# A change to a kernel

A Trainium2 kernel in raw Bass for eight cores. Each change is traced through the code before it is run; then its result is given, and at the end why.

## The inputs

From the reference program:

~~~python
D_MODEL = 1024
BATCH = 1
SEQ = 1024
DEPTH = 1
CHUNK = 64
Q_BLOCK = 128
MEM_LEN = 256
POOL_WIDTH = D_MODEL
POOL_WINDOWS = (2, 4, 8, 16)
POOL_GROUPS = len(POOL_WINDOWS)
POOL_GROUP_DIM = POOL_WIDTH // POOL_GROUPS
DIFF_HEADS = 8
DIFF_HEAD_DIM = 64
DIFF_WIDTH = DIFF_HEADS * 2 * DIFF_HEAD_DIM
LAMBDA_INIT_BASE = 0.8
LAMBDA_INIT_AMP = 0.6
LAMBDA_INIT_RATE = 0.3
REL_BUCKETS = 32
REL_MAX_DIST = 128
CROSS_HEADS = 4
CROSS_HEAD_DIM = D_MODEL // CROSS_HEADS
D_FF = 4 * D_MODEL
IN_WIDTH = POOL_WIDTH + 3 * DIFF_WIDTH
EPS = 1e-6
NEG_INF = -1e30
kernel_name = "hybrid_pool_diffattn_gated_encoder"
_drawn_inputs = setup_inputs
def setup_inputs(seed: int = 0) -> dict:
    key = jax.random.key(seed)
    ks = jax.random.split(key, 32)
    f32 = jnp.float32
    def nrm(k, shape, fan_in):
        return jax.random.normal(k, shape, f32) * (fan_in ** -0.5)
    def gain(k, shape):
        return 1.0 + 0.05 * jax.random.normal(k, shape, f32)
    L = DEPTH
    return {
        "x": jax.random.normal(ks[0], (BATCH, SEQ, D_MODEL), f32),
        "mem": jax.random.normal(ks[1], (BATCH, MEM_LEN, D_MODEL), f32),
        "norm_mix_g": gain(ks[2], (L, D_MODEL)),
        "w_in": nrm(ks[3], (L, D_MODEL, IN_WIDTH), D_MODEL),
        "w_pool_group": nrm(ks[4], (L, POOL_GROUPS, POOL_GROUP_DIM, POOL_GROUP_DIM), POOL_GROUP_DIM),
        "pool_scale": gain(ks[5], (L, POOL_WIDTH)),
        "w_a_proj": nrm(ks[6], (L, POOL_WIDTH, D_MODEL), POOL_WIDTH),
        "lambda_q1": 0.1 * jax.random.normal(ks[7], (L, DIFF_HEAD_DIM), f32),
        "lambda_k1": 0.1 * jax.random.normal(ks[8], (L, DIFF_HEAD_DIM), f32),
        "lambda_q2": 0.1 * jax.random.normal(ks[9], (L, DIFF_HEAD_DIM), f32),
        "lambda_k2": 0.1 * jax.random.normal(ks[10], (L, DIFF_HEAD_DIM), f32),
        "subln_g": gain(ks[11], (L, 2 * DIFF_HEAD_DIM)),
        "rel_bias": 0.1 * jax.random.normal(ks[12], (REL_BUCKETS, DIFF_HEADS), f32),
        "w_b_proj": nrm(ks[13], (L, DIFF_WIDTH, D_MODEL), DIFF_WIDTH),
        "w_gate": nrm(ks[14], (L, D_MODEL, 2 * D_MODEL), D_MODEL),
        "b_gate": 0.01 * jax.random.normal(ks[15], (L, 2 * D_MODEL), f32),
        "w_out": nrm(ks[16], (L, D_MODEL, D_MODEL), D_MODEL),
        "norm_cross_g": gain(ks[17], (L, D_MODEL)),
        "norm_mem_g": gain(ks[18], (L, D_MODEL)),
        "w_cq": nrm(ks[19], (L, D_MODEL, D_MODEL), D_MODEL),
        "w_ckv": nrm(ks[20], (L, D_MODEL, 2 * D_MODEL), D_MODEL),
        "w_co": nrm(ks[21], (L, D_MODEL, D_MODEL), D_MODEL),
        "norm_mlp_g": gain(ks[22], (L, D_MODEL)),
        "w_ff1": nrm(ks[23], (L, D_MODEL, D_FF), D_MODEL),
        "w_ff2": nrm(ks[24], (L, D_FF, D_MODEL), D_FF),
        "final_norm_g": gain(ks[25], (D_MODEL,)),
    }
def setup_inputs(seed=0):
    import zlib
    import numpy as np
    out = dict(_drawn_inputs(seed))
    spreads = {}
    factors = {'lambda_k1': 200.0,
     'lambda_q2': 8.0,
     'lambda_k2': 8.0,
     'subln_g': 2.698,
     'b_gate': 8.0,
     'norm_cross_g': 8.0,
     'norm_mem_g': 8.0,
     'lambda_q1': 64.0,
     'norm_mlp_g': 6.488}
    for name, (base, spread) in spreads.items():
        noise = np.random.default_rng([zlib.crc32(name.encode()), seed]).standard_normal(out[name].shape)
        drawn = base * np.exp(spread * noise) if base else spread * noise
        out[name] = __import__('jax').numpy.asarray(drawn.astype(out[name].dtype))
    for name, factor in factors.items():
        out[name] = (out[name] * factor).astype(out[name].dtype)
    return out
~~~

## The kernel

This version passes the check below. Parts that the changes do not touch are left out, as marked.

~~~python
from contextlib import ExitStack
import numpy as np
import concourse.bass as bass
import concourse.mybir as mybir
F32 = mybir.dt.float32
F32R = mybir.dt.float32r
ALU = mybir.AluOpType
ACT = mybir.ActivationFunctionType
AX = mybir.AxisListType
CORES = 8
P = 128
S = 1024
D = 1024
KT = D // P
ST = S // P
HALF = 512
HEADS = 8
# ... lines 18 to 30 left out
KB = 1024
# ... lines 32 to 40 left out
FIRST = {}
UNIT = {}
PLAN = []
DONE = {}
NEEDS = []
FIRST_READ = {}
LAST_READ = {}
RAW = []
NATIVE = set()
SPLIT = []
# ... lines 51 to 54 left out
PAIR = [(i, 2 * part + j) for part in range(2) for i in range(2) for j in range(2)]
def _units(job, matrix, row, col, row_tiles, count, lo=0):
    FIRST.setdefault(job, len(UNITS))
    for j in range(lo, count):
        UNIT[job, j] = len(UNITS)
        UNITS.append((matrix, row + j * row_tiles * P, col, row_tiles))
def _pair(name, matrix, lo=0, hi=8):
    FIRST.setdefault((name, 0), len(UNITS))
    for i, j in PAIR[lo:hi]:
        UNIT[(name, i), j] = len(UNITS)
        UNITS.append((matrix, 2 * j * P, i * HALF, 2))
def _place(what, bank=None, high=False):
    if bank is None:
        bank = _turn[0] % 4
        _turn[0] += 1
    BANK[what] = (bank, _fills[bank], _highs[bank])
    _fills[bank] += 1
    _highs[bank] += high
def _step(*step, units=()):
    PLAN.append(step)
    DONE[step] = len(PLAN)
# ... lines 76 to 78 left out
    NEEDS.append(max([NEEDS[-1] if NEEDS else 0] + [u + 1 for u in units]))
def _transposes(*what, bank=None, high=True):
    if bank is None:
        bank = 6 + _turn[1] % 2
        _turn[1] += 1
    _place(what, bank, high)
    _step(*what)
MEM_AT = 5
POOL_AT = (1, 3)
MIX_AT = 4
def _schedule():
    def wide(job, matrix, row, col, count=4, lo=0):
        _units(job, matrix, row, col, 2, count, lo)
# ... lines 92 to 95 left out
    def gate_units(part):
        for j in range(2):
            _units(("gate", part, j), "w_gate", part % 2 * HALF + j * 2 * P, part // 2 * HALF, 2, 1)
    k_units(0)
    v_units(0)
    for i in range(2):
        wide(("q", i), "w_in", 0, D + i * HALF)
    for h in range(HEADS - 1):
# ... lines 104 to 107 left out
        if h in POOL_AT:
            for g in range(GROUPS):
                job = "u", h // 2, g
                _units(job, "w_in", h // 2 * HALF, g * CDH, 4, 1)
                NATIVE.add(FIRST[job])
# ... lines 113 to 118 stand in the diff
    def cv_units(i, lo=0, hi=4):
        wide(("cv", i), "w_ckv", 0, D + i * HALF, hi, lo)
    ck_units(0)
# ... lines 122 to 136 stand in the diff
    NATIVE.update(UNIT[("cq", 0), j] for j in range(2))
    cv_units(0, lo=2)
    cv_units(1)
    _pair("co", "w_co")
    _pair("up", "w_ff1")
    NATIVE.update(UNIT[("up", i), j] for i in range(2) for j in range(2))
    for i in range(2, D_FF // HALF):
        wide(("up", i), "w_ff1", 0, i * HALF)
    for i in range(2):
        wide(("down", i), "w_ff2", 0, i * HALF, D_FF // (2 * P))
    def ck_steps(c, lo=0, hi=2, banks=(None, None)):
        if lo == 0:
            for d in range(2):
                _place(("ck", c, d), banks[d], high=True)
        for j in range(lo, hi):
            _step("ck", c, j, units=[UNIT[("ck", c), j]])
    def linear(*job, lo=0, hi=4):
        for j in range(lo, hi):
            _step(*job, j, units=[UNIT[job, j]])
    def k_part(h, half, part):
        if part == 0:
            _place(("k", h, half), half, high=True)
        _step("k", h, half, part, units=[FIRST[("k", h)]])
    def v_job(pair, j):
        _place(("v", pair, j), 2 + j % 2 if pair == 0 else j % 2)
        _step("v", pair, j, units=[FIRST[("v", pair)], FIRST[("v", pair)] + 1])
    def gate_steps(part):
        if part % 2 == 0:
            _place(("gate", part // 2), 2)
        for j in range(2):
            _step("gate", part, j, units=[FIRST[("gate", part, j)]])
# ... lines 168 to 170 left out
    def sum_squares(half):
        _place(("x squares", half), 4)
        _step("x squares", half)
    def rstd_rows(half):
        _place(("x rows", half), 5)
# ... lines 176 to 192 left out
    _transposes("q heads", 0, bank=6)
    linear("q", 1)
    for h in range(HEADS):
        last = h == HEADS - 1
        _place(("scores", h, 0), 4)
        _step("scores", h, 0)
# ... lines 199 to 202 left out
        _place(("scores", h, 1), 4)
        _step("scores", h, 1)
        if last:
            ck_steps(0, banks=(0, 1))
# ... lines 207 to 209 left out
        for i in range(2):
            _transposes("probs", h, i, high=False)
        if last:
            ck_steps(1, hi=1, banks=(2, 3))
        else:
            k_part(h + 1, 1, 1)
        if h == MIX_AT:
            for i in range(2):
                _transposes("u cols", i)
        _place(("attend", h), 1 if last else 3)
        _step("attend", h)
        if last:
            ck_steps(1, lo=1)
        else:
            gate_steps(h)
            if h == MIX_AT:
                for i in range(2):
                    _place(("mix", i), 3 * i)
                    _step("mix", i, units=[FIRST[("mix", i)]])
            if h == 1:
                _transposes("q heads", 1, bank=7)
# ... lines 231 to 236 stand in the diff
                    if h in POOL_AT:
                        if j % 2 == 0:
                            _place(("u", h // 2, j // 2), 2 + j // 2)
                        _step("u", h // 2, j, units=[FIRST["u", h // 2, j]])
                    if h == MEM_AT and j < 2:
                        _transposes("mem", 2 + j, high=False)
                    if h == MEM_AT and j == 2:
                        for i in range(2):
                            _transposes("mixed", i)
    _turn[0] = 0
    def two(name, after={}, banks=(None, None)):
        for i in range(2):
            _place((name, i), banks[i])
        for n, (i, j) in enumerate(PAIR):
            linear(name, i, lo=j, hi=j + 1)
            if n in after:
                after[n]()
    def cv_part(i, lo, hi):
        if lo == 0:
# ... lines 256 to 277 stand in the diff
    cv_part(0, 1, 2)
    two("cq")
    _transposes("cq cols", 0)
    cv_part(0, 2, 3)
    _transposes("cq cols", 1)
    cv_part(0, 3, 4)
    for i in range(2):
        _place(("cross scores", i), 4 + i)
        _step("cross scores", i)
    _turn[0] += 2
    cv_part(1, 0, 1)
    for i in range(2):
        _transposes("cross probs", i)
    cv_part(1, 1, 2)
    for i in range(2):
        _place(("cross out", i))
    _step("cross out", 0)
    cv_part(1, 2, 3)
    _transposes("cross cols", 0)
    cv_part(1, 3, 4)
    two("co", {1: lambda: _step("cross out", 1), 2: lambda: _transposes("cross cols", 1),
               6: lambda: _transposes("h mlp", 0)}, (4, 5))
    two("up", {1: lambda: _transposes("h mlp", 1)})
    _transposes("ff", 0)
    for i in range(2, D_FF // HALF):
        _place(("up", i))
        linear("up", i)
        _transposes("ff", i - 1)
    for i in range(2):
        _place(("down", i))
        linear("down", i, lo=0, hi=4)
        if i == 0:
            _transposes("ff", D_FF // HALF - 1)
        linear("down", i, lo=4, hi=16)
# ... lines 312 to 314 left out
def _slots(pools, free, skip=()):
    used = {}
    result = []
    for u in range(len(UNITS)):
# ... lines 319 to 321 left out
        slots = [(used.get((n, slot), -1), n, slot, step) for n, (count0, count, first, last, step) in enumerate(pools)
                 if first <= u < last for slot in range(count0, count0 + count)]
        before, n, slot, step = min(slots, key=lambda s: (free(s[0]) if s[0] >= 0 else DONE[s[3]] if s[3] else -1, s[2]))
        result.append((slot, before, DONE[step] if step else 0))
        used[n, slot] = u
# ... lines 327 to 343 stand in the diff
    (19, 2, FIRST["up", 0] + 4, END, ("cross out", 1)),
    (21, 2, FIRST["up", 0] + 8, END, ("co", 1, 3)),
]
SPLIT_POOLS = [
    (0, 4, 0, END, None),
    (12, 1, FIRST["q", 0], FIRST["q", 1], None),
    (13, 1, FIRST["q", 0], FIRST["k", 1], ("k", 0, 0, 1)),
    (14, 1, FIRST["q", 0], FIRST["k", 1], ("k", 0, 1, 1)),
    (4, 4, FIRST["ck", 0], FIRST["up", 0] + 8, ("gate", HEADS - 1, 1)),
    (8, 2, FIRST["up", 0], END, ("cross scores", 1)),
    (10, 2, FIRST["up", 0], END, ("cross out", 1)),
# ... lines 355 to 358 left out
def _raw_after(before, step):
    if before in NATIVE:
        return "step", LAST_READ[before]
    return ("unit", before) if before >= 0 else ("step", step) if step else None
RAW = [(slot, _raw_after(before, step)) for slot, before, step in _slots(RAW_POOLS, _split_at)]
LOADS = [sum(RAW[v][0] == RAW[u][0] for v in range(u + 1)) for u in range(len(UNITS))]
SPLIT = [s and (s[0], LAST_READ[s[1]] if s[1] >= 0 else s[2]) for s in _slots(SPLIT_POOLS, LAST_READ.get, NATIVE)]
def high_count(u):
    by_act = u >= HIGH_ACT or HIGH_EARLY[0] <= u < HIGH_EARLY[1]
    return by_act, sum((v >= HIGH_ACT or HIGH_EARLY[0] <= v < HIGH_EARLY[1]) == by_act for v in range(u + 1)
                       if v not in NATIVE)
def build(nc, t, out):
    ctx = ExitStack()
    with ctx:
# ... lines 373 to 403 left out
        MXH = at("mix_t_hi", [P, KT, P], 112 * KB, F32R)
        MXL = at("mix_t_lo", [P, KT, P], 120 * KB, F32R)
# ... lines 406 to 412 left out
        AH = [at(f"act_t_hi_{i}", [P, KT, P], (80 + 8 * i) * KB, F32R) for i in range(2)]
        AL = [at(f"act_t_lo_{i}", [P, KT, P], (84 + 8 * i) * KB, F32R) for i in range(2)]
        NAT = [at(f"natural_{i}", [P, D], (96 + 4 * i) * KB) for i in range(2)]
# ... lines 416 to 441 left out
        UN = keep("u_natural", [P, D])
# ... lines 443 to 451 left out
        GATE = keep("gates", [P, 2 * D])
# ... lines 453 to 489 left out
        banks = [ctx.enter_context(nc.psum_tensor(f"bank{b}", [P, HALF], F32)) for b in range(4)]
# ... lines 491 to 493 left out
        def sem(name):
            return ctx.enter_context(nc.semaphore(name))
# ... lines 496 to 525 left out
        mem_lo = [sem(f"mem_lo_{i}") for i in range(2)]
# ... lines 527 to 541 left out
        head_factors = sem("head_factors")
        heads_scaled = sem("heads_scaled")
        gate_done = sem("gate_done")
        pooled = sem("pooled")
# ... lines 546 to 551 stand in the diff
        out_gained = sem("out_gained")
        edge = sem("edge")
        fix_set = sem("fix_set")
        NORMS = ["mem", "subln", "h1", "h2", "h3"]
# ... lines 556 to 560 left out
        SCALED = {n: i + 1 for i, n in enumerate([(n, i) for n in ("mixed", "h cross", "h mlp") for i in range(2)])}
        def in_sbuf(*what):
            bank, n, _ = BANK[what]
            return bank_free[bank], n + 1
        def tiles(ap):
            return ap.rearrange("p (k c) -> p k c", c=P)
        def high_taken(*what):
# ... lines 568 to 574 stand in the diff
        def mem_low(engine, waits, i):
            ks = slice(4 * i, 4 * i + 4)
            waits.wait_ge(mem_hi, i + 1)
            engine.tensor_tensor(MNL[:, ks, :], MT[:, ks, :], MNH[:, ks, :].bitcast(F32),
                                 ALU.subtract).then_inc(mem_lo[i], 1)
        @block.sync
        def _(sp):
            def load_units(lo, hi):
                for u in range(lo, hi):
# ... lines 584 to 586 left out
                    slot, after = RAW[u]
                    if after:
                        kind, n = after
# ... lines 590 to 614 left out
            for i in range(3):
                sp.wait_ge(*in_sbuf("bias rows", i))
# ... lines 617 to 620 left out
            def load_bias(h):
                if h:
                    sp.wait_ge(*in_sbuf("scores", h - 1, 1))
# ... lines 624 to 628 left out
            sp.dma_start(GATE[:], t["b_gate"][0].partition_broadcast(P)).then_inc(gate_bias_loaded, 16)
# ... lines 630 to 640 left out
            sp.wait_ge(tensor_done, DONE["a", 1, 3])
            sp.dma_start(FG[:], t["final_norm_g"].partition_broadcast(P)).then_inc(final_gain_loaded, 16)
            load_units(FIRST["cv", 0], len(UNITS))
            for i in range(2):
                sp.wait_ge(out_ready[i], 1)
                c = slice(i * HALF, (i + 1) * HALF)
                sp.dma_start(out[:, c], NAT[1][:, c]).then_inc(out_stored, 16)
            sp.wait_ge(out_stored, 32)
        @block.gpsimd
        def _(pool):
            def high_parts(lo, hi):
                for u in range(lo, hi):
# ... lines 653 to 655 left out
                    slot, after = SPLIT[u]
                    if after:
                        pool.wait_ge(tensor_done, after)
                    nc.gpsimd.tensor_scalar(WH[slot][:], WR[RAW[u][0]][:], 1.0, 1.0, ALU.mult,
                                            ALU.mult).then_inc(w_hi, 1)
# ... lines 661 to 696 left out
        def _(pe):
# ... lines 698 to 703 left out
            def wait_taken(*what):
                pe.wait_ge(*in_sbuf(*what))
# ... lines 706 to 716 left out
            def linear(job, j, u, ah, al, k0=None, last=3):
                acc = fill(job) if j == 0 else PS[BANK[job][0]]
                if u in NATIVE:
                    w = native(u)
                else:
                    wh, wl = unit(u)
                for i in range(2):
                    k = 2 * j + i
                    if u in NATIVE:
                        ins = mm(acc, T32[:, 0, k * P:(k + 1) * P], w[:, i, :], start=k == 0, stop=False)
                    else:
                        ins = product(acc, ah[:, k, :], al[:, k, :], wh[:, i, :], wl[:, i, :], j == 0 and i == 0,
                                      j == last and i == 1)
                ins.then_inc(tensor_done, 1)
# ... lines 731 to 767 left out
            def scores(h, m):
                fill(("scores", h, m))
                if m == 0:
                    for half in range(2):
                        wait_taken("k", h, half)
                    wait_taken("q heads", h // 4)
# ... lines 774 to 780 left out
            def attend(h):
# ... lines 782 to 790 left out
            def ck_job(c, lo=0, hi=2):
                accs = [fill(("ck", c, d)) if lo == 0 else PS[BANK["ck", c, d][0]] for d in range(2)]
                for j in range(lo, hi):
                    if c > 1:
                        wh, wl = unit(UNIT[("ck", c), j])
                    else:
                        w = native(UNIT[("ck", c), j])
                    for i in range(4):
                        k = 4 * j + i
                        for d in range(2):
                            n = slice(d * P, (d + 1) * P)
                            if c > 1:
                                ins = product(accs[d][:, 0:MEM], wh[:, i, n], wl[:, i, n], MNH[:, k, :], MNL[:, k, :],
                                              k == 0, k == KT - 1)
                            else:
                                ins = mm(accs[d][:, 0:MEM], w[:, i, n], MT[:, k, :], start=k == 0, stop=k == KT - 1)
                    ins.then_inc(tensor_done, 1)
# ... lines 808 to 818 left out
            def gate(part):
# ... lines 820 to 833 left out
            def two(name, a, ready, after={}):
                for n, (i, j) in enumerate(PAIR):
                    half(name, i, a, ready, lo=j, hi=j + 1)
                    if n in after:
                        after[n]()
# ... lines 839 to 878 left out
            def u_part(n):
                half, g = divmod(n, GROUPS)
                acc = fill(("u", half, g // 2)) if g % 2 == 0 else PS[BANK["u", half, g // 2][0]]
                w = native(FIRST["u", half, g])
# ... lines 883 to 888 left out
            def u_transposes(i):
                wait_taken("u", 1, i)
                columns(("u cols", i), UN[:], i)
            def mix(i):
                wait_taken("u cols", i)
                acc = fill(("mix", i))
                wh, wl = unit(FIRST["mix", i])
# ... lines 896 to 901 left out
            def mixed_transposes(i):
                wait_taken("mix", i)
                columns(("mixed", i), UN[:], i)
            for h in range(HEADS - 1):
                scores(h, 0)
                k_part(h + 1, 0, 0)
                scores(h, 1)
# ... lines 909 to 913 left out
                if h == MIX_AT:
                    for i in range(2):
                        u_transposes(i)
                attend(h)
                gate(h)
# ... lines 919 to 924 stand in the diff
                    transposes(("mem", i), [MN[m][:, k * P:(k + 1) * P] for k in (2 * i, 2 * i + 1) for m in range(2)])
                if h == MEM_AT:
                    pe.wait_ge(mem_scaled, 2)
# ... lines 928 to 940 left out
            scores(h, 0)
            gate(h)
            scores(h, 1)
            for i in range(4):
                wait_taken("mem", i)
            ck_job(0)
            for i in range(2):
                probs_transposes(h, i)
            ck_job(1, hi=1)
            attend(h)
            ck_job(1, lo=1)
            A0, A1 = (AH[0], AL[0]), (AH[1], AL[1])
            def heads_transposes(i):
                pe.wait_ge(heads_scaled, 4 * i + 4)
                flipped(("heads", i), O[:].rearrange("p h e -> p (h e)"), i)
# ... lines 956 to 978 stand in the diff
            cv_units(0, 0, 1)
            for i in range(2):
                h_transposes("h cross", "out", i)
            cv_units(0, 1, 2)
            two("cq", A1, "h cross")
            def cq_transposes(i):
                wait_taken("cq", i)
                columns(("cq cols", i), NAT[0][:], i)
            def cross_scores(i):
                acc = fill(("cross scores", i))
                wait_taken("cq cols", i)
                for cl in range(2):
                    c = 2 * i + cl
                    for d in range(2):
                        wait_taken("ck", c, d)
# ... lines 994 to 997 left out
            def cross_out(i):
                acc = fill(("cross out", i))
                wait_taken("cross probs", i)
                for m in range(2):
                    wait_taken("cv", i, m)
# ... lines 1003 to 1016 left out
            for i in range(2):
                wait_taken("cross scores", i)
# ... lines 1019 to 1028 left out
            two("co", A1, "cross cols", {1: lambda: cross_out(1), 2: lambda: cross_transposes(1),
# ... lines 1030 to 1033 left out
            two("up", A0, "h mlp", {1: lambda: h_transposes("h mlp", "co", 1)})
            ff_transposes(0)
            for i in range(2, D_FF // HALF):
                half("up", i, A0)
                ff_transposes(i - 1)
            for i in range(2):
                for j in range(16):
# ... lines 1041 to 1044 left out
                    linear(("down", i), j, FIRST["down", i] + j, FTH, FTL, last=15)
        @block.scalar
        def _(act):
            A = nc.scalar.activation
            high = HIGH_ACT
            def high_for(*step, ahead=None):
                nonlocal high
                needed = NEEDS[DONE[step] - 1]
                if ahead is None:
                    ahead = SPLIT_AHEAD.get(step[0], 2) + HIGH_AHEAD
                while high < min(len(UNITS), needed + ahead):
                    if high in NATIVE:
                        high += 1
                        continue
                    slot, after = SPLIT[high]
                    if after > DONE[step]:
                        break
                    act.wait_ge(w_loaded[RAW[high][0]], 16 * LOADS[high])
                    if after:
                        act.wait_ge(tensor_done, after)
                    A(WH[slot][:], WR[RAW[high][0]][:], ACT.Copy).then_inc(w_hi_act, 1)
# ... lines 1066 to 1072 stand in the diff
                ins.then_inc(bank_hi[BANK[what][0]], 1)
            def square(what, src, out, column, scale=1.0):
                if SQUARED[what] > 1:
                    act.wait_ge(squared, SQUARED[what] - 1)
# ... lines 1077 to 1088 left out
            def x_roots(half):
                act.wait_ge(*in_sbuf("x squares", half))
                c = slice(C_X + 4 * half, C_X + 4 * half + 4)
                A(SQR[:, c], VAR[:, c], ACT.Sqrt).then_inc(x_root, 1)
            def rstd_row(half):
                finished("x rows", half)
                A(XRSTD[:, half * HALF:(half + 1) * HALF], PS[BANK["x rows", half][0]],
                  ACT.Copy).then_inc(bank_free[BANK["x rows", half][0]], 1)
            def take(dst, *job, step, scale=1.0):
                finished(*step)
                A(dst, PS[BANK[job][0]], ACT.Copy, scale=scale).then_inc(bank_free[BANK[job][0]], 1)
# ... lines 1100 to 1104 left out
            def signal_free(ins, *what):
                ins.then_inc(bank_free[BANK[what][0]], 1)
            def v_out(pair, lo=0, hi=4):
                for j in range(lo, hi):
                    finished("v", pair, j)
# ... lines 1110 to 1115 left out
            def exp(h, m):
                act.wait_ge(*in_sbuf("scores", h, m))
# ... lines 1118 to 1125 left out
            def head_square(h):
                act.wait_ge(*in_sbuf("attend", h))
# ... lines 1128 to 1144 left out
            def early_high(lo, hi):
                for u in range(lo, hi):
                    act.wait_ge(w_loaded[RAW[u][0]], 16 * LOADS[u])
                    slot, after = SPLIT[u]
                    if after:
                        act.wait_ge(tensor_done, after)
# ... lines 1151 to 1171 left out
            def q_high(i):
# ... lines 1173 to 1178 left out
                signal_high(A(QD[DH:P, hs, 1, :], bank[DH:P], ACT.Copy), "q heads", i)
# ... lines 1180 to 1183 left out
            def mem_out(i):
                finished("mem", i)
# ... lines 1186 to 1191 left out
            def u_first(i):
                finished("u", 0, 2 * i + 1)
                bank = BANK["u", 0, i][0]
                A(UN[:, i * HALF:(i + 1) * HALF], PS[bank], ACT.Copy).then_inc(bank_free[bank], 1)
            def scaled_high(a, *what):
                if what[0] != "mixed":
                    high_for(*what)
                act.wait_ge(scaled_t, SCALED[what])
                i = what[1]
                hi, scaled = (MXH, T32E) if what[0] == "mixed" else (AH[a], T32)
                signal_high(A(hi[:, 4 * i:4 * i + 4, :], scaled[:, i, :].rearrange("p (k c) -> p k c", c=P),
                              ACT.Copy), *what)
            for h in range(HEADS - 1):
# ... lines 1205 to 1213 left out
                    for m in range(2):
                        A(MN[m][:], MN[m][:], ACT.Copy, scale=RS[:, C_MEM + m:C_MEM + m + 1]).then_inc(mem_scaled, 1)
                k_high(h + 1, 1)
                if h == MIX_AT:
# ... lines 1218 to 1223 stand in the diff
                if h == MEM_AT - 1:
                    act.wait_ge(mem_loaded, 32)
                    for i in range(2):
                        square(("mem", i), MN[i][:], MSQ[:], SS[:, C_MEM + i:C_MEM + i + 1])
# ... lines 1228 to 1232 left out
                if h in (1, 3, 5):
                    for j in range(4):
# ... lines 1235 to 1239 left out
                        if h == MEM_AT and j == 2:
                            for i in range(2):
                                scaled_high(1, "mixed", i)
# ... lines 1243 to 1245 left out
            def ck_high(c):
                finished("ck", c, 1)
                for d in range(2):
                    signal_high(A(CKH[:, 2 * c + d, :], PS[BANK["ck", c, d][0]][:, 0:MEM], ACT.Copy), "ck", c, d)
            ck_high(0)
            for i in range(2):
                probs_out(h, i)
            for i in range(2):
# ... lines 1254 to 1274 stand in the diff
                act.wait_ge(*in_sbuf(*source, i))
                square((name, i), H[:, i * HALF:(i + 1) * HALF], SQ[:], SS[:, column + i:column + i + 1])
            for i in range(2):
                h_square("h1", ("out",), C_H1, i)
# ... lines 1279 to 1281 left out
            high_for("cq", 0, 1)
            act.wait_ge(rstd_ready, NORM["h1"])
            for i in range(2):
                take(NAT[0][:, i * HALF:(i + 1) * HALF], "cq", i, step=("cq", i, 3), scale=RS[:, C_H1:C_H1 + 1])
            columns_high(AH[0][:, 0:4, :], "cq cols", 0)
            def cv_out(i):
                high_for("cv", i, 3, ahead=4)
                act.wait_ge(tensor_done, DONE["cv", i, 3])
                for m in range(2):
                    signal_high(A(CVH[:, m, i * HALF:(i + 1) * HALF], PS[BANK["cv", i, m][0]], ACT.Copy), "cv", i, m)
            columns_high(AH[0][:, 4:8, :], "cq cols", 1)
            cv_out(0)
            for i in range(2):
                high_for("cross scores", i)
                act.wait_ge(cross_neg, i + 1)
                bank = BANK["cross scores", i][0]
# ... lines 1298 to 1304 left out
            for i in range(2):
                if i:
                    cv_out(1)
                finished("cross out", i)
# ... lines 1309 to 1322 left out
            high_for("up", 0, 3, ahead=3)
            act.wait_ge(rstd_ready, NORM["h2"])
            for i in range(D_FF // HALF):
                high_for("up", i, 3, ahead=(3 if i == 0 else 4 if i == D_FF // HALF - 1 else None))
                act.wait_ge(tensor_done, DONE["up", i, 3])
                bank = BANK["up", i][0]
                A(FN[:, i % 2, :], PS[bank], ACT.Relu, scale=RS[:, C_H2:C_H2 + 1]).then_inc(bank_free[bank], 1)
                act.wait_ge(*in_sbuf("up", i))
# ... lines 1331 to 1339 left out
            A(NAT[1][:, 0:HALF], NAT[0][:, 0:HALF], ACT.Copy, scale=RS[:, C_H3:C_H3 + 1]).then_inc(out_ready[0], 1)
        @block.vector
        def _(dve):
            V = nc.vector
            split = 0
# ... lines 1345 to 1350 left out
            def split_for(*step, ahead=None):
                nonlocal split
                needed = NEEDS[DONE[step] - 1]
                if ahead is None:
                    ahead = SPLIT_AHEAD.get(step[0], 2)
                while split < min(len(UNITS), needed + ahead):
                    if split in NATIVE:
                        split += 1
                        continue
                    slot, after = SPLIT[split]
                    if after > DONE[step]:
                        break
                    by_act, count = high_count(split)
                    dve.wait_ge(w_hi_act if by_act else w_hi, count)
                    V.tensor_tensor(WL[slot][:], WR[RAW[split][0]][:], WH[slot][:].bitcast(F32),
                                    ALU.subtract).then_inc(w_lo, 1)
                    split += 1
                assert split >= needed + min(ahead, 0), step
            def finished(*step):
                split_for(*step)
                dve.wait_ge(tensor_done, DONE[step])
            def bank_of(*what):
                return PS[BANK[what][0]]
            def signal_free(ins, *what):
                ins.then_inc(bank_free[BANK[what][0]], 1)
            def variance(name, last, c0, n, count, halves=False):
# ... lines 1377 to 1380 left out
                V.tensor_scalar(VAR[:, c], SS[:, c], 1.0 / count, EPS, ALU.mult, ALU.add).then_inc(var_ready, 1)
# ... lines 1382 to 1389 left out
            def columns_low(hi, lo, *what, scale=None):
                split_for(*what)
                dve.wait_ge(*high_taken(*what))
                if scale is None:
                    ins = V.tensor_tensor(lo, tiles(bank_of(*what)), hi.bitcast(F32), ALU.subtract)
                else:
                    ins = V.scalar_tensor_tensor(out=lo, in0=tiles(bank_of(*what)), scalar=scale, in1=hi.bitcast(F32),
                                                 op0=ALU.mult, op1=ALU.subtract)
                signal_free(ins, *what)
# ... lines 1399 to 1418 left out
            def x_norm(half):
                c = slice(C_X + 4 * half, C_X + 4 * half + 4)
                dve.wait_ge(tensor_done, DONE["x squares", half])
# ... lines 1422 to 1428 left out
                V.tensor_tensor(tiles(XDIAG[half][:]), RS[:, c].unsqueeze(2).broadcast_to([P, 4, P]),
                                IDN.unsqueeze(1).broadcast_to([P, 4, P]), ALU.mult).then_inc(x_diagonals, 1)
            def k_scale(h, half, ahead=None):
                split_for("k", h, half, 1, ahead=ahead)
                dve.wait_ge(*in_sbuf("x rows", half))
                dve.wait_ge(tensor_done, DONE["k", h, half, 1])
                V.tensor_tensor(PS[half], PS[half], XRSTD[:, half * HALF:(half + 1) * HALF],
                                ALU.mult).then_inc(k_scaled, 1)
            own = slice(HALF - XW, HALF)
            def pool_group(n):
# ... lines 1439 to 1448 left out
                if n >= 2:
                    dve.wait_ge(tensor_done, DONE["u", (n - 2) // GROUPS, (n - 2) % GROUPS])
# ... lines 1451 to 1467 left out
            def bias_scores(h, m, ahead=None):
                split_for("scores", h, m, ahead=0)
                dve.wait_ge(tensor_done, DONE["scores", h, m])
# ... lines 1471 to 1475 left out
            def combine(h):
# ... lines 1477 to 1479 left out
                V.scalar_tensor_tensor(out=PM[:, 0, :], in0=PM[:, 1, :], scalar=CMB[:, h:h + 1], in1=PM[:, 0, :],
                                       op0=ALU.mult, op1=ALU.add).then_inc(probs_ready, 1)
# ... lines 1482 to 1486 left out
                signal_free(V.tensor_scalar(O[:, h, :], bank_of("attend", h)[:, 0:P], 1.0, None, ALU.mult), "attend", h)
# ... lines 1488 to 1491 left out
                signal_free(V.scalar_tensor_tensor(out=g, in0=bank_of("gate", j), scalar=RS[:, C_X + ST - 1:C_X + ST],
                                                   in1=g, op0=ALU.mult, op1=ALU.add), "gate", j)
            def scaled_columns(gain, *what):
                i = what[1]
                finished(*what)
                scaled = tiles((T32E if what[0] == "mixed" else T32)[:, i, :])
                V.tensor_tensor(scaled, tiles(bank_of(*what)),
                                CC[:, gain + 4 * i:gain + 4 * i + 4].unsqueeze(2).broadcast_to([P, 4, P]),
                                ALU.mult).then_inc(scaled_t, 1)
# ... lines 1501 to 1512 left out
            for i in range(3):
                dve.wait_ge(tensor_done, DONE["bias rows", i])
# ... lines 1515 to 1538 left out
            V.tensor_tensor(XR[:], XR[:], XRSTD[:, S - XW:S].unsqueeze(1).broadcast_to([P, KT, XW]),
                            ALU.mult).then_inc(own_t, 1)
            split_for("q", 1, 2, ahead=0)
            dve.wait_ge(own_t, 2)
            V.tensor_scalar(XR[:, :, 0:HALO], XR[:, :, 0:HALO], HON, None, ALU.mult).then_inc(own_t, 1)
            split_for("q", 1, 3, ahead=0)
            def q_low(i):
                split_for("q heads", i, ahead=0)
                dve.wait_ge(*high_taken("q heads", i))
                bank = bank_of("q heads", i).rearrange("p (h c) -> p h c", c=P)
                hs = slice(4 * i, 4 * i + 4)
                for m in range(2):
                    r = slice(m * DH, (m + 1) * DH)
                    for rr in range(2):
                        ins = V.tensor_tensor(QL[rr * DH:(rr + 1) * DH, hs, m, :], bank[r],
                                              QD[r, hs, m, :].bitcast(F32), ALU.subtract)
                signal_free(ins, "q heads", i)
            q_low(0)
            split_for("q", 1, 3, ahead=1)
            split_for("scores", 0, 0, ahead=0)
# ... lines 1559 to 1562 left out
            for h in range(HEADS - 1):
# ... lines 1564 to 1567 left out
                combine(h)
                k_scale(h + 1, 0)
                k_low(h + 1, 0)
                if h == MEM_AT:
                    reciprocal("mem", C_MEM, 2)
                probs_splits(h)
                if h % 2 or h == HEADS - 2:
                    split_for("gate", h, 1, ahead=1)
                k_scale(h + 1, 1)
                if h % 2 and h < HEADS - 2:
                    split_for("v", (h + 1) // 2, 0, ahead=-1)
                if h == MIX_AT:
                    split_for("mix", 0, ahead=0)
                k_low(h + 1, 1)
                if h == MIX_AT:
# ... lines 1583 to 1586 left out
                if h == MIX_AT:
# ... lines 1588 to 1590 left out
                if h in (0, 2, 4):
                    split_for("scores", h + 1, 0, ahead=1)
# ... lines 1593 to 1601 left out
                if h == 3:
                    for i in range(2):
                        c = slice(i * HALF, (i + 1) * HALF)
                        dve.wait_ge(tensor_done, DONE["u", 1, 2 * i + 1])
                        signal_free(V.tensor_tensor(UN[:, c], bank_of("u", 1, i), UN[:, c],
                                                    ALU.add), "u", 1, i)
                if h == MEM_AT:
                    v_splits((h + 1) // 2, hi=2)
                    for i in range(2):
                        scaled_columns(V_POOL, "mixed", i)
                    for i in range(2):
# ... lines 1613 to 1618 stand in the diff
                split_for("ck", c, 1)
                for d in range(2):
                    dve.wait_ge(*high_taken("ck", c, d))
                    signal_free(V.tensor_tensor(CKL[:, 2 * c + d, :], bank_of("ck", c, d)[:, 0:MEM],
                                                CKH[:, 2 * c + d, :].bitcast(F32), ALU.subtract), "ck", c, d)
            bias_scores(h, 0, ahead=0)
            bias_scores(h, 1, ahead=0)
            gate_in(h // 2)
# ... lines 1627 to 1633 stand in the diff
            rstd("subln", ("head", h), C_SUB, HEADS, P)
            V.tensor_tensor(SCL[:], RS[:, C_SUB:C_SUB + HEADS], RL[:, :, 0], ALU.mult).then_inc(head_factors, 1)
            ck_low(1)
# ... lines 1637 to 1662 stand in the diff
                finished(job, i, last)
                signal_free(V.tensor_tensor(H[:, c], bank_of(job, i), H[:, c], ALU.add), job, i)
            dve.wait_ge(residual_loaded, 16)
            for i in range(2):
# ... lines 1667 to 1673 left out
            def cv_splits(i, ahead=None):
                split_for("cv", i, 3, ahead=ahead)
                c = slice(i * HALF, (i + 1) * HALF)
                for m in range(2):
                    dve.wait_ge(*high_taken("cv", i, m))
                    signal_free(V.tensor_tensor(CVL[:, m, c], bank_of("cv", i, m), CVH[:, m, c].bitcast(F32),
                                                ALU.subtract), "cv", i, m)
            columns_low(AH[0][:, 4:8, :], AL[0][:, 4:8, :], "cq cols", 1)
            split_for("cv", 0, 3, ahead=1)
            for i in range(2):
                cs = slice(2 * i, 2 * i + 2)
                finished("cross scores", i)
                follows(V.reduce_max(CMX[:, cs], bank_of("cross scores", i).rearrange("p (c m) -> p c m", c=2), AX.X))
                V.tensor_scalar(CNM[:, cs], CMX[:, cs], -(CDH ** -0.5), None, ALU.mult).then_inc(cross_neg, 1)
            cv_splits(0, ahead=3)
            for i in range(2):
                cs = slice(2 * i, 2 * i + 2)
                dve.wait_ge(*in_sbuf("cross scores", i))
# ... lines 1692 to 1695 left out
            split_for("cv", 1, 3, ahead=2)
# ... lines 1697 to 1721 left out
            for i in range(2):
# ... lines 1723 to 1725 left out
                if i == 0:
                    dve.wait_ge(final_gain_loaded, 16)
                    dve.wait_ge(*in_sbuf("down", 0))
                    V.tensor_tensor(NAT[0][:, 0:HALF], H[:, 0:HALF], FG[:, 0:HALF], ALU.mult).then_inc(out_gained, 1)
            rstd("h3", ("h3", 1), C_H3, 1, D, halves=True)
            V.scalar_tensor_tensor(out=NAT[1][:, HALF:], in0=H[:, HALF:], scalar=RS[:, C_H3:C_H3 + 1], in1=FG[:, HALF:],
                                   op0=ALU.mult, op1=ALU.mult).then_inc(out_ready[1], 1)
# ... lines 1733 to 1773 left out
~~~

## The check

Each version is built for the chip and then run in the instruction-level simulator with its race detector on. The run must end, and the outputs must be finite and agree with the reference within bounds. A version can fail by a data race, a semaphore race, a deadlock, NaN or inf, wrong values, a read of memory that it has not written, or a refusal by the build. The simulator fills memory that was never written with NaN and refuses most reads of bytes that still belong to an earlier tile.

## Change 1, to the kernel above

~~~diff
--- before.py
+++ after.py
@@ -113,6 +113,7 @@
         if h == MIX_AT:
             for i in range(2):
                 _units(("mix", i), "w_pool_group", i * HALF, 0, 4, 1)
+    _pair("a", "w_a_proj")
     gate_units(HEADS - 1)
     def ck_units(c, lo=0, hi=2):
         _units(("ck", c), "w_ckv", 0, c * CDH, 4, hi, lo)
@@ -122,15 +123,10 @@
     NATIVE.update(UNIT[("ck", 0), j] for j in range(2))
     ck_units(1)
     NATIVE.update(UNIT[("ck", 1), j] for j in range(2))
-    _pair("a", "w_a_proj", 0, 2)
-    ck_units(2, hi=1)
-    _pair("a", "w_a_proj", 2, 4)
-    ck_units(2, lo=1)
-    _pair("a", "w_a_proj", 4)
-    wide(("b", 0), "w_b_proj", 0, 0)
-    ck_units(3, hi=1)
-    wide(("b", 1), "w_b_proj", 0, HALF)
-    ck_units(3, lo=1)
+    ck_units(2)
+    ck_units(3)
+    for i in range(2):
+        wide(("b", i), "w_b_proj", 0, i * HALF)
     _pair("out", "w_out")
     cv_units(0, hi=2)
     _pair("cq", "w_cq")
@@ -231,6 +227,11 @@
             if h == MEM_AT:
                 for i in range(2):
                     _transposes("mem", i, high=False)
+            if h == HEADS - 2:
+                for i in range(2):
+                    _place(("a", i), i)
+                for i, j in PAIR:
+                    linear("a", i, lo=j, hi=j + 1)
             if h % 2:
                 for j in range(4):
                     v_job((h + 1) // 2, j)
@@ -256,22 +257,17 @@
             for t in range(2):
                 _place(("cv", i, t), high=True)
         linear("cv", i, lo=lo, hi=hi)
-    def a_then(n):
-        if n in (2, 3):
-            _transposes("heads", n - 2)
-        if n in (1, 3):
-            ck_steps(2, lo=n // 2, hi=n // 2 + 1)
-    two("a", {n: lambda n=n: a_then(n) for n in range(4)})
-    _place(("b", 0))
-    linear("b", 0)
+    ck_steps(2)
     ck_steps(3, hi=1)
-    _place(("b", 1))
-    linear("b", 1, hi=3)
+    _transposes("heads", 0)
+    ck_steps(3, lo=1)
+    _transposes("heads", 1)
+    for i in range(2):
+        _place(("b", i))
+        linear("b", i, hi=4 - i)
     _transposes("merged", 0)
     linear("b", 1, lo=3)
-    ck_steps(3, lo=1)
-    _transposes("merged", 1)
-    two("out")
+    two("out", {2: lambda: _transposes("merged", 1)})
     cv_part(0, 0, 1)
     for i in range(2):
         _transposes("h cross", i)
@@ -327,17 +323,17 @@
     return result
 END = len(UNITS)
 HIGH_EARLY = (FIRST["q", 0], FIRST["q", 1])
-HIGH_ACT = FIRST["ck", 1]
+HIGH_ACT = FIRST["a", 0]
 HIGH_AHEAD = 2
 RAW_POOLS = [
     (0, 4, 0, END, None),
     (5, 1, 0, END, None),
     (6, 1, 0, FIRST["v", 1], None),
     (4, 1, FIRST["k", 5], END, ("u", 1, 3)),
-    (6, 1, FIRST["k", HEADS - 1], END, ("mixed", 1)),
-    (7, 1, FIRST["b", 0], END, ("heads", 1)),
+    (6, 1, FIRST["out", 0], END, ("merged", 1)),
+    (7, 1, FIRST["b", 1], END, ("heads", 1)),
     (8, 2, FIRST["out", 0], END, ("merged", 1)),
-    (10, 2, FIRST["a", 0], UNIT[("cv", 0), 3] + 1, ("attend", HEADS - 1)),
+    (10, 2, FIRST["ck", 2], UNIT[("cv", 0), 3] + 1, ("attend", HEADS - 1)),
     (12, 2, FIRST["b", 0], UNIT[("cv", 0), 3] + 1, ("ck", 2, 0)),
     (14, 4, FIRST["up", 0] + 2, END, ("cv", 1, 3)),
     (18, 1, FIRST["ck", 1], END, ("scores", HEADS - 1, 1)),
@@ -546,6 +542,7 @@
         mem_scaled = sem("mem_scaled")
         scaled_t = sem("scaled_t")
         merged = sem("merged")
+        a_gated = sem("a_gated")
         cross_neg = sem("cross_neg")
         ff_squared = sem("ff_squared")
         out_ready = [sem(f"out_ready_{i}") for i in range(2)]
@@ -568,7 +565,7 @@
             bank, _, n = BANK[what]
             return bank_hi[bank], n + 1
         def split_before_bias(h):
-            return NEEDS[DONE["scores", h, 1] - 1] + (4 if h in (1, 3, 5) else 5 if h == MIX_AT else 3)
+            return NEEDS[DONE["scores", h, 1] - 1] + (4 if h in (1, 3, 5) else 5 if h == MIX_AT else 2 if h == HEADS - 2 else 3)
         block = ctx.enter_context(nc.Block())
         def unit_view(slot, u):
             return slot[:].rearrange("p (k n) -> p k n", k=UNITS[u][3])
@@ -919,6 +916,8 @@
                 if h == MIX_AT:
                     for i in range(2):
                         mix(i)
+                if h == HEADS - 2:
+                    two("a", (MXH, MXL), "mixed")
                 if h == 1:
                     q_heads(1)
                 def mem_transposes(i):
@@ -956,23 +955,18 @@
             def merged_transposes(i):
                 pe.wait_ge(merged, i + 1)
                 flipped(("merged", i), NAT[0][:], i)
-            def a_then(n):
-                if n in (2, 3):
-                    heads_transposes(n - 2)
-                if n == 1:
-                    for i in range(2):
-                        pe.wait_ge(mem_lo[i], 1)
-                if n in (1, 3):
-                    ck_job(2, lo=n // 2, hi=n // 2 + 1)
-            two("a", (MXH, MXL), "mixed", {n: lambda n=n: a_then(n) for n in range(4)})
+            for i in range(2):
+                pe.wait_ge(mem_lo[i], 1)
+            ck_job(2)
+            ck_job(3, hi=1)
+            heads_transposes(0)
+            ck_job(3, lo=1)
+            heads_transposes(1)
             half("b", 0, A1, "heads")
-            ck_job(3, hi=1)
             half("b", 1, A1, "heads", hi=3)
             merged_transposes(0)
             half("b", 1, A1, lo=3)
-            ck_job(3, lo=1)
-            merged_transposes(1)
-            two("out", A0, "merged")
+            two("out", A0, "merged", {2: lambda: merged_transposes(1)})
             def h_transposes(name, source, i):
                 wait_taken(source, i)
                 columns((name, i), H[:], i)
@@ -1066,7 +1060,7 @@
                     high += 1
                 assert high >= min(needed, len(UNITS)), step
             def finished(*step):
-                if DONE[step] >= DONE["scores", HEADS - 1, 0]:
+                if DONE[step] >= DONE["a", 0, 0]:
                     high_for(*step)
                 act.wait_ge(tensor_done, DONE[step])
             def signal_high(ins, *what):
@@ -1218,6 +1212,11 @@
                     for i in range(2):
                         columns_high(UTH[:, 4 * i:4 * i + 4, :], "u cols", i)
                 head_square(h)
+                if h == HEADS - 2:
+                    for i, j in PAIR:
+                        high_for("a", i, j, ahead=1)
+                    for i in range(2):
+                        take(UN[:, i * HALF:(i + 1) * HALF], "a", i, step=("a", i, 3))
                 if h == MIX_AT:
                     for i in range(2):
                         take(UN[:, i * HALF:(i + 1) * HALF], "mix", i, step=("mix", i))
@@ -1254,21 +1253,22 @@
                 A(MNH[:, 4 * i:4 * i + 4, :], MT[:, 4 * i:4 * i + 4, :], ACT.Copy).then_inc(mem_hi, 1)
             high_for("attend", h, ahead=4)
             head_square(h)
-            high_for("a", 0, 1, ahead=0)
+            high_for("ck", 2, 0, ahead=0)
             root("subln", C_SUB, HEADS)
             ck_high(1)
-            high_for("a", 0, 1)
+            high_for("ck", 2, 0)
             act.wait_ge(head_factors, 1)
             for h in range(HEADS):
                 A(O[:, h, :], O[:, h, :], ACT.Copy, scale=SCL[:, h:h + 1]).then_inc(heads_scaled, 1)
             for i in range(2):
                 columns_high(AH[1][:, 4 * i:4 * i + 4, :], "heads", i, scale=GSUB[:, 0:1])
-            ck_high(2)
+                if i == 0:
+                    ck_high(2)
+            ck_high(3)
             for j in range(4):
                 act.wait_ge(*in_sbuf("gate", j))
             A(GATE[:], GATE[:], ACT.Sigmoid).then_inc(gate_done, 1)
             columns_high(AH[0][:, 0:4, :], "merged", 0)
-            ck_high(3)
             columns_high(AH[0][:, 4:8, :], "merged", 1)
             def h_square(name, source, column, i):
                 high_for(*source, i, 15 if source[0] == "down" else 3)
@@ -1613,6 +1613,8 @@
                         scaled_low(1, "mixed", i)
                     v_splits((h + 1) // 2, lo=2)
                 if h == HEADS - 2:
+                    for i, j in PAIR:
+                        split_for("a", i, j, ahead=0)
                     split_for("gate", h + 1, 1, ahead=0)
             h = HEADS - 1
             def ck_low(c):
@@ -1627,7 +1629,6 @@
             combine(h)
             ck_low(0)
             probs_splits(h)
-            split_for("a", 0, 1, ahead=0)
             for i in range(2):
                 mem_low(V, dve, i)
             head_out(h)
@@ -1637,26 +1638,28 @@
             for i in range(2):
                 ks = slice(4 * i, 4 * i + 4)
                 columns_low(AH[1][:, ks, :], AL[1][:, ks, :], "heads", i, scale=GSUB[:, 0:1])
+                if i == 0:
+                    ck_low(2)
             def gated_a(i):
                 c = slice(i * HALF, (i + 1) * HALF)
-                finished("a", i, 3)
+                dve.wait_ge(*in_sbuf("a", i))
                 dve.wait_ge(gate_done, 1)
-                signal_free(V.tensor_tensor(NAT[0][:, c], bank_of("a", i), GATE[:, c], ALU.mult), "a", i)
+                V.tensor_tensor(NAT[0][:, c], UN[:, c], GATE[:, c], ALU.mult).then_inc(a_gated, 1)
             def gated_b(i):
                 c = slice(i * HALF, (i + 1) * HALF)
                 g = GATE[:, D + i * HALF:D + (i + 1) * HALF]
                 finished("b", i, 3)
                 signal_free(V.tensor_tensor(g, bank_of("b", i), g, ALU.mult), "b", i)
                 dve.wait_ge(*in_sbuf("b", i))
+                dve.wait_ge(a_gated, i + 1)
                 V.tensor_tensor(NAT[0][:, c], NAT[0][:, c], g, ALU.add).then_inc(merged, 1)
-            split_for("a", 1, 3, ahead=1)
-            ck_low(2)
+            ck_low(3)
+            split_for("b", 0, 3, ahead=1)
             for i in range(2):
                 gated_a(i)
             gated_b(0)
             columns_low(AH[0][:, 0:4, :], AL[0][:, 0:4, :], "merged", 0)
             gated_b(1)
-            ck_low(3)
             columns_low(AH[0][:, 4:8, :], AL[0][:, 4:8, :], "merged", 1)
             def add_to_h(job, i, last):
                 c = slice(i * HALF, (i + 1) * HALF)
~~~

### Trace

1. The hunks, in order.
 - Units: all eight "a" units move ahead of `gate_units(HEADS - 1)`. ck 2, ck 3 and b become contiguous.
 - Plan: at h == 6, `_place(("a", i), i)` takes banks 0 and 1, and eight "a" steps come before the loop under `if h % 2`. The tail becomes ck 2, ck 3 first half, heads 0, ck 3 second half, heads 1, b 0, b 1 (3 steps), merged 0, b 1 last, then out with merged 1 after its third step.
 - Pools: `HIGH_ACT` becomes `FIRST["a", 0]`. Raw slots 6, 7, 10 and 11 get later first units.
 - New semaphore `a_gated`. `split_before_bias(6)` drops from 3 to 2.
 - PE: `two("a", (MXH, MXL), "mixed")` at h == 6, and a reordered tail.
 - ACT: threshold of `finished`, "a" evacuated to UN at h == 6, ck_high reordered.
 - DVE: splits for "a" at h == 6, `gated_a` reads UN, and ck_low is moved.

2. PE order against plan order at h == 6. The plan is: attend 6, gate part 6, then (the mem and q-heads branches are false at 6) the eight a steps. PE runs `attend(h)`, `gate(h)`, then `two("a", ...)`. `two` walks PAIR, with `half(..., lo=j, hi=j + 1)` for each (i, j), as the plan does. `tensor_done` counts agree.

3. PE tail against the plan. After `attend` 7 and `ck_job(1, lo=1)`, the plan has ck 2 steps 0 and 1, ck 3 step 0, heads 0, ck 3 step 1, heads 1, b 0 steps 0..3, b 1 steps 0..2, merged 0, b 1 step 3, out with merged 1 after n = 2. `hi=4 - i` gives 4 and 3. PE has `ck_job(2)`, `ck_job(3, hi=1)`, heads 0, `ck_job(3, lo=1)`, heads 1, `half("b", 0)`, `half("b", 1, hi=3)`, merged 0, b 1 from 3, then out. The orders match.

4. Banks. `_turn[0] = 0` precedes the tail. The ck 2 accumulators take 0, 1; ck 3 takes 2, 3; b takes 0, 1; out takes 2, 3; cv 0 takes 0, 1; cq takes 2, 3. At the h == 6 place, banks 0 and 1 were last given to k 7 halves 0 and 1, and v jobs use them only at odd h. Then ck 0 takes 0, 1 at h == 7, after a. `fill` follows the `_fills` counts, which `_place` builds in call order: k(7,0), k(7,1), a 0, a 1, ck(0,0), ck(0,1). Bank 1 next has attend 7, then ck(2,1). The PE issue order per bank is the same.

5. Does each fill have one release? k 7 is released by its consumers as before. "a" is released by `take(UN[...], "a", i, ...)`, which increments `bank_free` once. The old release in `gated_a` is gone, so the count stays one. `in_sbuf("a", i)` in `gated_a` waits for n + 1 on bank i, which means the take completed. The count cannot be met by another fill, since fill n + 1 follows that release.

6. UN reuse. The writers through the name UN are `u_first`, the DVE add at h == 3, the mix take at h == 4, and now a. Its readers after the mix are `mixed_transposes` at h == 5 (`columns(("mixed", i), UN[:], i)`). The a take waits for step ("a", i, 3), which PE completes after the mixed transposes. `tensor_done` covers them. `gated_a` is the last reader.

7. Operand MXH/MXL. They are written at h == MEM_AT by `scaled_high(1, "mixed", i)` (ACT) and `scaled_low`. Does PE wait for both? `two` passes ready "mixed" to `half`, whose body is unprinted, but the old call was identical in form. MXH sits at 112 KB to 116 KB and MXL at 120 KB. Raw and WH aliases in that span are not printed. The old code read them later, so their lifetime now ends earlier.

8. High splitting. `HIGH_ACT = FIRST["a", 0]` puts units of a, gate 7, ck and later on ACT. Pool's `high_parts` upper bound is unprinted; presumably it uses HIGH_ACT. `high_count` is keyed on the same constant. The threshold DONE["a", 0, 0] makes every later ACT `finished` call `high_for`. The plan steps after it include gate 7, scores 7 and so on. Unit order at this point is a (8 units), gate 7 (2 units), ck 0 (native), ck 1 (native), ck 2, ck 3.

9. ACT and DVE at h == 6, traced for a cycle. ACT, after `head_square(6)`, runs `high_for("a", i, j, ahead=1)` for eight steps. Step n needs a units up to n, so with ahead=1 it converts through unit n + 1, unless `after > DONE[step]`. Split slots 0..3 are the only general pool here, since (4, 4, FIRST["ck", 0], ...) starts later. The slots rotate: a unit m reuses the slot of the unit four earlier in split order, whose last read is step m - 4. `act.wait_ge(tensor_done, after)` thus waits for step a m - 4, which PE reaches given WL of a through m - 4.

10. DVE side. After `head_out(6)` (in lines partly left out) and the gate, `split_for("a", i, j, ahead=0)` goes step by step, waiting on `w_hi_act` counts. ACT supplies these without needing DVE beyond earlier splits. For a unit 4, ACT waits for a step 0, which needs WL of a unit 0; DVE produces that before it asks for unit 4. The chain descends.

11. Does `split_before_bias(6)` reach an ACT-split unit? It is NEEDS at scores(6,1) plus 2 where it was 3. NEEDS is a running maximum. At scores(6,1) the units needed are through k 7 if k_part(7, 0, 0) precedes it in the plan. The next units are v 3's absence at h == 6, gate 6 (2 units), then a. Plus 2 reaches exactly gate 6's two units and stops short of a. Plus 3 would have reached a unit 0. The lowering fits.

12. Other DVE calls near there. `if h % 2 or h == HEADS - 2: split_for("gate", h, 1, ahead=1)` runs at h == 6, after `probs_splits(h)`, before `k_scale(h + 1, 1)`. NEEDS at ("gate", 6, 1) covers both gate units, and ahead=1 adds a unit 0. That unit's high part is now made by ACT, where before it was gate 7's unit from Pool. DVE therefore waits here for `w_hi_act` to count a unit 0.13. Can ACT have made a unit 0 by then? In the h == 6 body, ACT's printed order is `k_high(h + 1, 1)`, then `head_square(h)`, then the new `high_for("a", i, j, ahead=1)`. `finished` calls `high_for` only when `DONE[step] >= DONE["a", 0, 0]`, and ("k", 7, 1, 1) and every other step up to gate 6 come earlier. So a unit 0 is first made after `head_square(6)`.

14. `head_square(6)` begins `act.wait_ge(*in_sbuf("attend", h))`. That count is raised by DVE's `signal_free(V.tensor_scalar(O[:, h, :], bank_of("attend", h)...` in the head output. In the loop, attend 6 comes in the plan after `k_part(7, 1, 1)`, so its evacuation stands after `probs_splits(6)`. The gate split follows `probs_splits(h)` directly, and DVE is a strict FIFO. DVE stops in that split, ACT stops in `head_square(6)`, and each waits for the other.

15. Could `if after > DONE[step]: break` save DVE? a unit 0 takes one of split slots 0..3, choosing the least last read. Its predecessors are gate 6's two units, k 7 and an older one; the older one's last read precedes ("gate", 6, 1). The break does not fire. `high_count` counts `HIGH_EARLY` plus this unit, so the earlier ACT splits cannot satisfy it. If the left-out lines ordered gate 6's units before k 7, the "+ 2" before the bias would reach a units sooner still. Either order blocks. Lines 1205 to 1213 are left out; a `high_for` there reaching a is not shown and the diff adds none.

16. Remaining places. `a_gated` counts 1 and 2 from one engine in order, and `gated_b(i)` waits for i + 1, so it is unambiguous. NAT[0] is written by `gated_a` and added in `gated_b` after that wait. Merged 0 reads it after `merged` >= 1. ck_high(2), then heads 1, then ck_high(3) on ACT matches DVE's heads 0, ck_low(2), heads 1, ck_low(3).

17. Weighing. Data flow, banks and UN reuse close on printed lines. The unaltered `split_for("gate", h, 1, ahead=1)` at h == 6 now reaches past gate 6 into a unit 0, which ACT makes behind a wait on DVE's later work. This holds on every schedule, as both queues are in order. The forecast is a deadlock; the residual doubt is the unseen ACT lines.

Verdict before the run: it deadlocks (chance of passing: 17 in 100).

### Result

The version deadlocked.

~~~text
DeadlockException: Deadlock detected!
simulate(): machine quiescent with 32 timeline(s) still parked — deadlock:
  core 0 I-2622: parked on SemWait { wait: SyncWait { sync_type: semaphore, id: 142, ant_name: Some("w_lo"), wait_mode: sem_ge_imm, wait_value: Some(41), wait_reg: None }, receive_overhead_ns: 29 }
  core 0 I-327: parked on SemWait { wait: SyncWait { sync_type: semaphore, id: 142, ant_name: Some("w_lo"), wait_mode: sem_ge_imm, wait_value: Some(41), wait_reg: None }, receive_overhead_ns: 0 }
  core 0 I-4206: parked on SemWait { wait: SyncWait { sync_type: semaphore, id: 161, ant_name: Some("k_scaled"), wait_mode: sem_ge_imm, wait_value: Some(16), wait_reg: None }, receive_overhead_ns: 8 }
~~~

## Trying a fix

Steps 12 and 13 name the fault. Forty non-native units precede "a" (11 before the loop, then 7 k, 14 gate, 6 v, 2 mix, taking `v_units` as two units each), so `w_lo` 41 is its first. `k_scaled` 16 places ACT's stop at `k_high(7, 1)`, before step 14's `head_square(6)`; DVE raises it after the gate split.

~~~diff
--- before.py
+++ after.py
@@ -1573,5 +1573,5 @@
                 probs_splits(h)
                 if h % 2 or h == HEADS - 2:
-                    split_for("gate", h, 1, ahead=1)
+                    split_for("gate", h, 1, ahead=0 if h == HEADS - 2 else 1)
                 k_scale(h + 1, 1)
                 if h % 2 and h < HEADS - 2:
~~~

At h == 6 DVE now stops its splits after gate 6, whose high parts likely come from Pool, and goes on to `k_scale(7, 1)` and the head output. ACT then reaches `high_for("a", ...)` and the new DVE loop splits the "a" units step by step. No count changes. The remaining risk is a left-out call or `SPLIT_AHEAD` entry that still reaches "a", or a second fault in the reordered tail, pools and loads that the deadlock hid. Chance of passing: 66 in 100.

The patched version passed the check.

The pass confirms that DVE's look-ahead to the first "a" unit closed the cycle, and that the moved units, pools and tail pass with it; no run tested those hunks singly, and the patched version was not run on a chip. The patch cures the fault and gives up only that early low half beside `k_scale(7, 1)`. "places ACT's stop at `k_high(7, 1)`" guesses at that helper's left-out body: the message names the semaphore but not the waiting engine.

## Why change 1 failed

The rule comes from the code: an engine must not await a conversion while the converter still waits for that engine's later work. Before the change, one unit beyond gate 6 was gate 7's first. Its high half likely came from Pool, below the old `HIGH_ACT = FIRST["ck", 1]`, so DVE's wait there did not depend on ACT. The Trainium skill's page "PSUM — Partial Sum Buffer" states that the ScalarE and VectorE queues are strict FIFO, so a chip would hang too (not run).

The trace in hindsight. The forecast was right. Step 12, whose last lines are its thirteenth point, decided it. Step 14 is likely false in "ACT stops in `head_square(6)`": `k_high(h + 1, 1)` stands earlier on ACT, and the message shows `k_scaled` still short, so the cycle runs through `k_scale(7, 1)`. Step 8's Pool bound was presumed, and step 11 took the unit order from left-out lines. Step 15 left open an unseen earlier `high_for`; the result shows that none supplied the first "a" unit in time.

To carry over. When units are reordered or their conversion moves to another engine, recompute at each unchanged look-ahead call which unit it now reaches, and check that the engine making that unit needs, before it makes it, nothing that the caller does only after that call.
